# A change to a kernel

A Trainium2 kernel in raw Bass for eight cores. Each change is traced through the code before it is run; then its result is given, and at the end why.

## The inputs

From the reference program:

~~~python
D_MODEL = 1024
BATCH = 1
SEQ = 1024
DEPTH = 2
DEC_BATCH = 8
DEC_SEQ = 4
PAST_LEN = 4096
PAGE_SIZE = 128
D_CONV_A = D_MODEL // 2
D_CONV_B = D_MODEL // 2
CONV_A_WIDTH = 31
CONV_B_WIDTH = 3
N_HEADS = 8
Q_LORA = 384
KV_LORA = 256
QK_NOPE = 128
QK_ROPE = 64
V_DIM = 128
ROPE_THETA = 10000.0
SM_SCALE = (QK_NOPE + QK_ROPE) ** -0.5
Q_BLOCK = 128
D_FF = -(-8 * D_MODEL // (3 * 256)) * 256
N_CONV_LAYERS = (DEPTH + 1) // 2
N_MLA_LAYERS = DEPTH // 2
RMS_EPS = 1e-6
LN_EPS = 1e-5
kernel_name = "hybrid_conformer_shortconv_mla_decoder_step"
~~~

The reference program's inputs, by name, type and shape, before any split over the cores:

~~~text
x_prompt: float32 [1, 1024, 1024]
x_sample: float32 [8, 4, 1024]
state_conv_a: float32 [1, 8, 30, 512]
state_conv_b: float32 [1, 8, 2, 512]
cache_kv_latent: float32 [1, 320, 128, 256]
cache_k_rope: float32 [1, 320, 128, 64]
page_table: int32 [8, 32]
mix_pre_gain: float32 [2, 1024]
mix_post_gain: float32 [2, 1024]
ffn_pre_gain: float32 [2, 1024]
ffn_post_gain: float32 [2, 1024]
w_ffn_gate: float32 [2, 1024, 2816]
w_ffn_up: float32 [2, 1024, 2816]
w_ffn_down: float32 [2, 2816, 1024]
w_in_conv: float32 [1, 1024, 2560]
conv_a_w: float32 [1, 31, 512]
conv_a_b: float32 [1, 512]
ln_a_gain: float32 [1, 512]
ln_a_bias: float32 [1, 512]
conv_b_w: float32 [1, 3, 512]
w_out_conv: float32 [1, 1024, 1024]
w_in_mla: float32 [1, 1024, 704]
q_norm_gain: float32 [1, 384]
w_uq: float32 [1, 384, 1536]
kv_norm_gain: float32 [1, 256]
w_uk: float32 [1, 256, 8, 128]
w_uv: float32 [1, 256, 8, 128]
w_o_mla: float32 [1, 1024, 1024]
~~~

## The kernel

This version passes the check below. Parts that the changes do not touch are left out, as marked.

~~~python
from contextlib import ExitStack
import numpy as np
import concourse.bass as bass
from concourse import mybir
F32 = mybir.dt.float32
F32R = mybir.dt.float32r
I32 = mybir.dt.int32
U32 = mybir.dt.uint32
ALU = mybir.AluOpType
ACT = mybir.ActivationFunctionType
AX_X = mybir.AxisListType.X
CORES = 8
# ... lines 13 to 22 left out
PAIR, GW = 340, 348
ALL_GROUPS = [slice(0, PAIR), slice(PAIR, 2 * PAIR), slice(2 * PAIR, TOKENS)]
D = 1024
DC = D // P
# ... lines 27 to 42 left out
ROW_MIX_PRE, ROW_MIX_POST, ROW_FFN_PRE, ROW_FFN_POST = 0, 16, 32, 48
# ... lines 44 to 51 left out
def split_product(pe, out, w_hi, w_lo, x_hi, x_lo, chunks, part=None):
# ... lines 53 to 59 left out
        self.groups = groups
        self.widths = [s.stop - s.start for s in groups]
        self.gw, self.tokens = max(self.widths), groups[-1].stop
class Norm:
# ... lines 64 to 66 left out
        sem = lambda n: nc.alloc_semaphore(f"{n}_{tag}")
        half = max((unit[3] + 1) // 2 for unit in units) * c.gw
        squares, self.rstd = space or [ctx.enter_context(nc.sbuf_tensor(f"norm_{n}_{tag}", [P, size], F32))[:]
                                       for n, size in (("squares", 2 * half), ("rstd", c.gw))]
        self.squares = [squares[:, j * half:(j + 1) * half].rearrange("p (k n) -> p k n", n=c.gw) for j in range(2)]
        self.total = total or ctx.enter_context(nc.psum_tensor(f"total_{tag}", [P, c.gw], F32))
        self.ready = ready or (lambda eng, g: None)
# ... lines 74 to 77 left out
    def count(self, u, kind):
        kinds = ("pre", "late") if kind in ("pre", "late") else (kind,)
        return sum(unit[1] in kinds for unit in self.units[:u + 1])
# ... lines 81 to 97 left out
    def wait_unit(self, eng, u):
        kind = self.units[u][1]
        if kind == "plain":
            eng.wait_ge(self.scaled, u + 1)
        else:
            for part in (self.residual_pool, self.residual_dve) if kind == "post" else (self.lo_pool, self.lo_dve):
                eng.wait_ge(part, self.count(u, kind))
# ... lines 105 to 119 left out
        (first, rest), chunks = self.squares, self.units[u][3]
# ... lines 121 to 153 left out
    def scale(self, dve, u, between=lambda: None):
# ... lines 155 to 181 left out
    def share(self, eng, u, part):
# ... lines 183 to 189 left out
        elif kind in ("pre", "late"):
            if kind == "late" and col is not None:
                if part:
                    for i, done in enumerate((self.lo_pool, self.lo_dve)):
                        eng.wait_ge(self.hi_set, 2 * self.count(u, kind) - 1 + i)
                        for k in range(*self.shares(u)[i]):
                            ins = eng.scalar_tensor_tensor(out=c.lo[:, k, at], in0=dst[:, k, at], scalar=c.param[:, col + k:col + k + 1],
# ... lines 197 to 218 left out
class Stream:
    def __init__(self, nc, c, tag, views, slots, first=0, gains=lambda n: None, whole=lambda n: True, released=None):
        self.c, self.views, self.slots, self.first, self.gains, self.whole = c, views, slots, first, gains, whole
        self.released = released or (lambda n: (self.lo_set, self.whole_count(n)))
        sem = lambda n: nc.alloc_semaphore(f"weights_{n}_{tag}")
        self.landed = [sem(f"landed{r}") for r in range(len(c.raw))]
        self.hi_set, self.lo_set, self.folded = sem("hi"), sem("lo"), sem("folded")
# ... lines 226 to 229 left out
    def landed_count(self, n):
        return 16 * sum(len(self.copies(i)) for i in range(n, self.first - 1, -len(self.landed)))
# ... lines 232 to 243 left out
        eng.wait_ge(self.folded, sum(self.gains(i) is not None for i in range(self.first, n + 1)))
# ... lines 245 to 252 left out
    def low(self, pool, n):
        s, r = self.slots(n), n % len(self.landed)
        pool.wait_ge(self.hi_set, self.whole_count(n))
        pool.tensor_tensor(self.c.w_lo[s][:], self.c.raw[r][:], self.c.w_hi[s][:].bitcast(F32), ALU.subtract).then_inc(self.lo_set, 1)
# ... lines 257 to 259 left out
    def product(self, pe, out, n, c, g, part=None):
# ... lines 261 to 270 left out
RAW = 3
# ... lines 272 to 283 left out
LOAD_RING, LOAD_LEAD, SPREADS = 4, 1, 2
TILES = QT + 1
def front_stage(nc, c, t):
    mix = c.acc
    with ExitStack() as ctx:
        sb = lambda n, s, d=F32: ctx.enter_context(nc.sbuf_tensor(n, s, d))
        sem = lambda n: nc.alloc_semaphore(n)
        ps = lambda n, s: ctx.enter_context(nc.psum_tensor(n, s, F32))
# ... lines 292 to 300 left out
        mean, rstd = flat[:, rest:rest + GW], [flat[:, rest + (1 + g) * GW:rest + (2 + g) * GW] for g in range(GROUPS)]
# ... lines 302 to 305 left out
        done, taken = sem("projected"), sem("products_taken")
# ... lines 307 to 309 left out
        early_hi, silu_done = sem("first_mix_hi"), sem("ln_silu_done")
# ... lines 311 to 317 left out
        stream = Stream(nc, c, "conv", conv_and_out_views(t), lambda n: n % RAW if n < CONV_BLOCKS else OUT_SLOT[n - CONV_BLOCKS])
# ... lines 319 to 331 left out
        landed = [sem(f"rows{i}_landed") for i in range(LOAD_RING)]
# ... lines 333 to 338 left out
        normed, operand_hi, operand_lo = sem("rows_normed"), sem("normed_hi_set"), sem("normed_lo_set")
# ... lines 340 to 492 left out
        def _(act):
# ... lines 494 to 529 left out
            def silu(g):
                act.wait_ge(scaled, g + 1)
                for k in range(CC):
                    act.activation(mix[:, k, c.groups[g]], mix[:, k, c.groups[g]], ACT.Silu, bias=c.param[:, ROW_LN_B + k:ROW_LN_B + k + 1],
                                   scale=c.param[:, ROW_LN_G + k:ROW_LN_G + k + 1]).then_inc(silu_done, 1)
# ... lines 535 to 649 left out
        def _(dve):
# ... lines 651 to 703 left out
            def norm_rows(i):
# ... lines 705 to 709 left out
                for k in range(DC):
                    ins = dve.scalar_tensor_tensor(out=mix[:, k, at], in0=c.y[:, k, at], scalar=c.param[:, ROW_MIX_PRE + k:ROW_MIX_PRE + k + 1],
# ... lines 712 to 758 left out
def out_stage(nc, c, t):
# ... lines 760 to 765 left out
    with ExitStack() as ctx:
        sb = lambda n, s, d=F32: ctx.enter_context(nc.sbuf_tensor(n, s, d))
        sem = lambda n: nc.alloc_semaphore(n)
        more = [[sb(f"w_out_{n}{j}", [P, DC, P], F32R) for j in range(3)] for n in ("hi", "lo")]
# ... lines 770 to 774 left out
        done, taken, hi_set, lo_pool, lo_dve = sem("out_done"), sem("out_taken"), sem("mix_hi"), sem("mix_lo_pool"), sem("mix_lo_dve")
        turned, turned_kept, stored = sem("state_turned"), sem("state_kept"), c.stored
        def ready(eng, g):
            eng.wait_ge(taken, max(n for n, x in enumerate(tiles) if x[1] == g) + 1)
        norm = Norm(nc, ctx, c, "out0", [(G0, "post", c.acc, DC, ROW_MIX_POST, c.acc), (G0, "pre", c.y, DC, ROW_FFN_PRE, c.acc),
                                         (G1, "post", c.acc, DC, ROW_MIX_POST, c.acc)],
                    space=(squares[:], sb("out_rstd", [P, GW])[:]), ready=ready, folds=2)
        views, ffn = conv_and_out_views(t), ffn_views(t, 0)
        stream = Stream(nc, c, "out", lambda raw, n: views(raw, n) if n < CONV_BLOCKS + DC else ffn(raw, n - CONV_BLOCKS - DC),
                        lambda n: OUT_SLOT[n - CONV_BLOCKS] if n < CONV_BLOCKS + DC else FFN_FIRST_SLOTS[n - CONV_BLOCKS - DC], first=CONV_BLOCKS + 2,
                        gains=lambda n: ffn_gains(n - CONV_BLOCKS - DC) if n >= CONV_BLOCKS + DC else None)
# ... lines 786 to 862 left out
        def _(pool):
            def low(g):
                pool.wait_ge(hi_set, 2 * g - 1)
                pool.tensor_tensor(c.lo[:, 0:POOL, c.groups[g]], c.acc[:, 0:POOL, c.groups[g]], c.hi[:, 0:POOL, c.groups[g]].bitcast(F32),
                                   ALU.subtract).then_inc(lo_pool, 1)
# ... lines 868 to 896 left out
FFN_PAIRS = FC // 2
FIRST_UNIT, LAST_UNIT = 2, FC - 1
# ... lines 899 to 907 left out
    what, f = FFN_SEQ[n]
# ... lines 909 to 927 left out
        what, f = FFN_SEQ[n]
# ... lines 929 to 932 left out
class OwnQueries:
    PIECES = GROUPS + 1
    def __init__(self, nc, norm, c, own, stream, first, bank, space):
        sem = lambda n: nc.alloc_semaphore(f"own_{n}")
        self.norm, self.c, self.own, self.stream, self.first = norm, c, own, stream, first
# ... lines 938 to 944 left out
        own.acc, own.y_kept, self.rstd = places
        self.picked, self.done, self.root_picked = sem("tokens_picked"), sem("queries_done"), sem("inverse_roots_picked")
# ... lines 947 to 962 left out
    def pe(self, pe):
# ... lines 964 to 969 left out
        mm.then_inc(self.done, 1)
    def dve(self, dve):
        dve.wait_ge(self.done, 1)
        dve.wait_ge(self.root_picked, self.PIECES)
        dve.tensor_tensor(self.own.acc, self.bank, self.rstd.to_broadcast([P, QC, OWN_TOKENS]), ALU.mult)
HALF = DC // 2
LOW_K, HIGH_K = slice(0, HALF), slice(HALF, DC)
PARTS = ("A21", "A22", "S1", "A11", "S2", "A12", "S3", "S4")
SUM_PARTS = ("S2", "S1", "S3", "S4")
# ... lines 979 to 992 stand in the diff
    order = [(f, g) for g in range(G) for f in (0, 1)]
    at = {x: n for n, x in enumerate(order)}
    FIRST = len(order)
    def before(f, g):
        return at[f - 1, g] + 1
    def count(groups, f, g):
        return at[f, g] + 1 if f < FIRST_UNIT else FIRST + G * (f - FIRST_UNIT) + groups(f).index(g) + 1
    def silu_groups(f):
        return (G1, G0, LATE_GROUP) if f == LAST_UNIT else (LATE_GROUP, G0, G1)
    hidden_groups = silu_groups
    def split_groups(f):
# ... lines 1004 to 1007 left out
    LAST_DOWN = (FFN_PAIRS - 1) * DC * G
    with ExitStack() as ctx:
        sb = lambda n, s, d=F32: ctx.enter_context(nc.sbuf_tensor(n, s, d))
        sem = lambda n: nc.alloc_semaphore(n)
        ps = lambda n: ctx.enter_context(nc.psum_tensor(n, [P, 512], F32))
        hi_slots, lo_slots = c.w_hi, c.w_lo
        c.w_hi, c.w_lo = hi_slots + [sb("w_down_hi", [P, DC, P], F32R)], lo_slots + [sb("w_down_lo", [P, DC, P], F32R)]
        hidden = sb("hidden", [P, max(TOKENS, DC * OWN_TOKENS)])
# ... lines 1016 to 1020 left out
        gate_bank, up_bank, down_bank = [ps(f"gate_bank{g}") for g in range(G)], [ps(f"up_bank{g}") for g in range(G)], [ps(f"down_bank{j}") for j in range(2)]
        bank_a, bank_b, bank_c, side = gate_bank[G0], up_bank[G0], gate_bank[G1], up_bank[G1]
        gate_done, up_done, silu_done, hidden_set = sem("gate_done"), sem("up_done"), sem("silu_done"), sem("hidden_set")
        gate_scaled, silu_scaled = sem("gate_scaled"), sem("silu_scaled")
        hid_hi_set, hid_lo_set, down_done, down_added = sem("hidden_hi_set"), sem("hidden_lo_set"), sem("down_done"), sem("down_added")
        key_done, key_taken = sem("keys_done"), sem("keys_taken")
        part_hi, part_lo, weights_summed = sem("part_hi_set"), sem("part_lo_set"), sem("weights_summed")
# ... lines 1028 to 1033 stand in the diff
            eng.wait_ge(down_added, down_at[FFN_PAIRS - 1, DC - 1, g] + 1)
        units = [(g, "post", c.acc, DC, ROW_FFN_POST, c.acc) for g in range(G)] + [(g, "late", c.y, DC, None, c.y) for g in range(G)]
        LATE = G
        SUM_BEHIND = (4, 7, KEY_BLOCKS * G - 1)
        key_norm = Norm(nc, ctx, c, "key0", units, space, gate_bank[0], summed)
# ... lines 1039 to 1043 left out
        stream = Stream(nc, c, "ffn", ffn_views(t, 0), ffn_slot, first=2, gains=ffn_gains, whole=whole_block, released=released)
        BLOCKS = len(FFN_SEQ) + KEY_BLOCKS
        queries = OwnQueries(nc, key_norm, c, own, stream, BLOCKS, down_bank[0], hidden)
        block = ctx.enter_context(nc.Block())
        last_banks = down_bank + [bank_c, bank_b, side, up_bank[LATE_GROUP], gate_bank[LATE_GROUP]]
# ... lines 1049 to 1056 stand in the diff
            what, f = FFN_SEQ[n]
            if what == "down":
                if f < 2:
                    return (gate_done, up_done)[f], at[1, G - 1] + 1
                return down_done, f // 2 * DC * G
            return ()
        def unit_count(f, what):
            return len(UNIT) * (f - FIRST_UNIT) + unit_order(f).index(what) + 1
        def part_count(f, part):
            return len(PARTS) * (f - FIRST_UNIT) + PARTS.index(part) + 1
        def weight_sum_count(f, part):
            return len(WEIGHT_SUMS) * (f - FIRST_UNIT) + WEIGHT_SUMS.index(part) + 1
        def joined_count(f, what):
            return len(JOINED) * (f - FIRST_UNIT) + joined_order(f).index(what) + 1
        def token_sum_count(what):
            return TOKEN_SUMS.index(what) + 1
        def token_split_count(what):
            return TOKEN_SPLITS.index(what) + 1
# ... lines 1075 to 1084 left out
        pair0, pair1 = c.groups[G0], c.groups[G1]
# ... lines 1086 to 1089 left out
        b11, b12, b21, b22 = c.acc[:, LOW_K, pair0], c.acc[:, LOW_K, pair1], c.acc[:, HIGH_K, pair0], c.acc[:, HIGH_K, pair1]
# ... lines 1091 to 1095 left out
        def raw_part(part, f):
            gate, up = (c.raw[block_at[what, f] % RAW] for what in ("gate", "up"))
            return {"A11": gate[:, LOW_K, :], "A12": gate[:, HIGH_K, :], "A21": up[:, LOW_K, :], "A22": up[:, HIGH_K, :],
                    "S2": gate[:, LOW_K, :], "S4": gate[:, HIGH_K, :], "S3": up[:, LOW_K, :], "S1": up[:, HIGH_K, :]}[part]
        def part_place(part, f):
            if part in SUM_PARTS:
# ... lines 1102 to 1107 stand in the diff
                stream.load(sp, n)
            sp.wait_ge(unit_done, unit_count(LAST_UNIT, "P3"))
            for g in range(G):
                sp.dma_start(c.y[:, :, c.groups[g]], t["spill"][:, :, c.groups[g]]).then_inc(y_back[g], 16)
            for n in range(BLOCKS, BLOCKS + QC):
                stream.load(sp, n)
        @block.tensor
        def _(pe):
            def half(f, g, name, bank, used, done):
                stream.wait(pe, block_at[name, f])
# ... lines 1118 to 1120 left out
            def gate(f, g):
# ... lines 1122 to 1124 left out
            def down(n):
                q, m, g = down_tiles[n]
                slots = [ffn_slot(block_at["down", 2 * q + j]) for j in range(2)]
                stream.wait(pe, block_at["down", 2 * q + 1])
                pe.wait_ge(hid_lo_set, count(split_groups, 2 * q + 1, g))
                if n >= LAST_DOWN:
                    if n - LAST_DOWN >= len(last_banks):
                        pe.wait_ge(down_added, n - len(last_banks) + 1)
# ... lines 1133 to 1140 stand in the diff
                              lambda k: hid_hi[:, k, c.groups[g]], lambda k: hid_lo[:, k, c.groups[g]], 2).then_inc(down_done, 1)
            def operand(k, g):
                return (lambda j: c.hi[:, k, c.groups[g]][:, j, :]), (lambda j: c.lo[:, k, c.groups[g]][:, j, :])
            def token_sum(what):
                return (lambda j: sum_hi_at[what][:, j, :]), (lambda j: sum_lo_chunk(what, j))
            def product(f, part, x, bank, first=True, last=True):
                hi, lo = part_place(part, f)
# ... lines 1148 to 1154 left out
            def unit(f):
# ... lines 1156 to 1158 left out
                for what in unit_order(f):
# ... lines 1160 to 1173 left out
                    elif what == "P4":
                        if f == FIRST_UNIT:
                            pe.wait_ge(sum_lo, token_split_count("T4"))
                        pe.wait_ge(joined, joined_count(f, "U2"))
                        mm = product(f, "A22", token_sum("T4"), b)
                    elif what == "P5":
                        if f == FIRST_UNIT:
                            pe.wait_ge(silu_done, count(silu_groups, f - 1, G1))
                            pe.wait_ge(sum_lo, token_split_count("T1"))
                        else:
                            pe.wait_ge(hidden_set, count(hidden_groups, f - 1, G1))
                        mm = product(f, "S1", token_sum("T1"), cc)
                    elif what == "P7":
# ... lines 1187 to 1192 stand in the diff
                    elif what == "P3":
# ... lines 1194 to 1204 stand in the diff
            for f, g in order:
                if f == 0 and g:
                    norm.wait_group(pe, g)
                gate(f, g)
                if (f, g) == (0, 0):
# ... lines 1210 to 1225 left out
            for n, (b, g) in enumerate(key_tiles):
# ... lines 1227 to 1229 left out
                if n < len(key_banks):
                    pe.wait_ge(down_added, len(down_tiles))
                else:
                    pe.wait_ge(key_taken, n - len(key_banks) + 1)
                stream.product(pe, key_banks[n % len(key_banks)][:, 0:c.widths[g]], len(FFN_SEQ) + b, c, g).then_inc(key_done, 1)
                if n == 1:
                    key_norm.sum(pe, G - 1)
                if n in SUM_BEHIND:
                    key_norm.sum(pe, LATE + SUM_BEHIND.index(n))
            queries.pe(pe)
        @block.scalar
        def _(act):
# ... lines 1242 to 1247 stand in the diff
                    return
                act.wait_ge(gate_done, at[f, g] + 1)
                if f:
                    act.wait_ge(hid_lo_set, before(f, g))
                act.activation(hidden[:, c.groups[g]], gate_bank[g][:, 0:c.widths[g]], ACT.Silu).then_inc(silu_done, 1)
            def silu_in_place(f, g):
                act.wait_ge(joined, joined_count(f, ("C11", "C12")[g]))
                act.activation(hidden[:, c.groups[g]], hidden[:, c.groups[g]], ACT.Silu).then_inc(silu_done, 1)
            def split(f, g):
                act.wait_ge(hidden_set, count(hidden_groups, f, g))
                if f >= FIRST_UNIT:
                    act.wait_ge(down_done, f // 2 * DC * G)
                act.copy(hid_hi[:, f % 2, c.groups[g]], hidden[:, c.groups[g]]).then_inc(hid_hi_set, 1)
            def keep_first(f):
                act.wait_ge(unit_done, unit_count(f, "P1"))
                act.wait_ge(hid_lo_set, count(split_groups, f - 1, G0))
                act.copy(hidden[:, pair0], bank_a[:, 0:PAIR]).then_inc(first_kept, 1)
            def part_high(part, f):
                if part in SUM_PARTS:
                    act.wait_ge(weights_summed, weight_sum_count(f, part))
                    i = len(SUM_PARTS) * (f - FIRST_UNIT) + SUM_PARTS.index(part) - len(sum_ring)
                    if i >= 0:
# ... lines 1270 to 1288 stand in the diff
            norm.square(act, 0)
            high(block_at["gate", 1])
            high(block_at["up", 1])
            norm.root(act, 0)
            silu(0, 0)
# ... lines 1294 to 1299 left out
            silu(0, 1)
            norm.high(act, 2)
            split(0, 1)
            norm.square(act, 2)
            act.dma_start(t["spill"], c.y[:]).then_inc(y_spilled, 16)
            silu(1, 1)
            split(1, 1)
            norm.root(act, 2)
            for what in TOKEN_SPLITS:
                token_sum_high(what)
            silu(0, LATE_GROUP)
            split(0, LATE_GROUP)
            for part in ("A21", "A22", "S1", "A11"):
                part_high(part, FIRST_UNIT)
            silu(1, LATE_GROUP)
            for part in ("S2", "A12", "S3"):
                part_high(part, FIRST_UNIT)
# ... lines 1317 to 1335 stand in the diff
                    split(f, G1)
                else:
                    for g in split_groups(f):
                        split(f, g)
            f = LAST_UNIT
# ... lines 1341 to 1372 left out
        def _(pool):
            def part_low(part, f):
                hi, lo = part_place(part, f)
                pool.wait_ge(part_hi, part_count(f, part))
                pool.tensor_tensor(lo, raw_part(part, f), hi.bitcast(F32), ALU.subtract).then_inc(part_lo, 1)
            def low(what, f):
                stream.low(pool, block_at[what, f])
            low("gate", 1)
            low("up", 1)
# ... lines 1382 to 1387 stand in the diff
            pool.tensor_tensor(b11, b22, b11, ALU.add).then_inc(tokens_summed, 1)
            pool.wait_ge(tokens_summed, token_sum_count("T2"))
            pool.tensor_tensor(b21, b21, b11, ALU.subtract).then_inc(tokens_summed, 1)
            for part in PARTS[:PARTS.index("S4")]:
# ... lines 1392 to 1397 stand in the diff
                    part_low(part, f + 1)
            part_low("S4", LAST_UNIT)
            low("down", LAST_UNIT - 1)
            low("down", LAST_UNIT)
# ... lines 1402 to 1418 left out
        def _(dve):
            def scale_gate(f):
                part, n = c.groups[LATE_GROUP], c.widths[LATE_GROUP]
                if f < FIRST_UNIT:
# ... lines 1423 to 1429 stand in the diff
            def scale_silu(f):
                part, n = c.groups[LATE_GROUP], c.widths[LATE_GROUP]
                dve.wait_ge(silu_done, count(silu_groups, f, LATE_GROUP))
                dve.tensor_tensor(hidden[:, part], hidden[:, part], norm.rstd[:, 0:n], ALU.mult).then_inc(silu_scaled, 1)
            def multiply(f, g):
                up = up_bank[g][:, 0:c.widths[g]]
                if f >= FIRST_UNIT and g == G0:
                    dve.wait_ge(joined, joined_count(f, "C21"))
                    up = bank_b[:, 0:PAIR]
                elif f >= FIRST_UNIT and g == G1:
                    dve.wait_ge(joined, joined_count(f, "C22"))
                    up = bank_c[:, 0:PAIR]
                elif f >= FIRST_UNIT:
# ... lines 1443 to 1449 stand in the diff
                dve.tensor_tensor(hidden[:, c.groups[g]], up, hidden[:, c.groups[g]], ALU.mult).then_inc(hidden_set, 1)
            def low(f, g):
                dve.wait_ge(hid_hi_set, count(split_groups, f, g))
                dve.tensor_tensor(hid_lo[:, f % 2, c.groups[g]], hidden[:, c.groups[g]], hid_hi[:, f % 2, c.groups[g]].bitcast(F32),
# ... lines 1454 to 1460 stand in the diff
                    dve.wait_ge(hid_lo_set, count(split_groups, f - 1, G1))
                    ins = dve.tensor_tensor(second, b, first, ALU.add)
# ... lines 1463 to 1469 stand in the diff
                    ins = dve.tensor_tensor(second, cc, second, ALU.add)
                elif what == "C22":
                    dve.wait_ge(joined, joined_count(f, "U3"))
                    ins = dve.tensor_tensor(cc, cc, between, ALU.add)
                elif what == "C21":
                    dve.wait_ge(unit_done, unit_count(f, "P4"))
                    dve.wait_ge(joined, joined_count(f, "U3"))
                    ins = dve.tensor_tensor(b, b, between, ALU.add)
                elif what == "C11":
                    dve.wait_ge(unit_done, unit_count(f, "P2"))
                    dve.wait_ge(first_kept, f - FIRST_UNIT + 1)
                    ins = dve.tensor_tensor(first, a, first, ALU.add)
                else:
                    dve.wait_ge(unit_done, unit_count(f, "P3"))
                    dve.wait_ge(joined, joined_count(f, "W"))
                    ins = dve.tensor_tensor(second, d, second, ALU.add)
# ... lines 1486 to 1496 stand in the diff
                    dve.tensor_tensor(into, raw_part("S1", f), raw_part("A11", f), ALU.subtract).then_inc(weights_summed, 1)
                else:
                    dve.wait_ge(weights_summed, weight_sum_count(f, "S2"))
                    dve.tensor_tensor(into, raw_part("A12", f), raw_part("S2", f), ALU.subtract).then_inc(weights_summed, 1)
            def token_sum_low(what):
                dve.wait_ge(sum_hi, token_split_count(what))
                if what == "T3":
                    dve.wait_ge(norm.summed, 3)
                for k, lo in sum_lo_at[what]:
                    ins = dve.tensor_tensor(lo, sum_raw[what][:, k, :], sum_hi_at[what][:, k, :].bitcast(F32), ALU.subtract)
                ins.then_inc(sum_lo, 1)
            def add(n):
                q, m, g = down_tiles[n]
                dve.wait_ge(down_done, n + 1)
                out, part = c.acc[:, m, c.groups[g]], bank_of_down(n)[:, 0:c.widths[g]]
# ... lines 1512 to 1517 stand in the diff
                    dve.tensor_tensor(out, out, part, ALU.add).then_inc(down_added, 1)
            norm.fold(dve, 0)
            norm.scale(dve, 0, lambda: multiply(0, 0))
            norm.fold(dve, 1)
# ... lines 1522 to 1527 left out
            multiply(0, 1)
            norm.share(dve, 2, 1)
            low(0, 1)
            multiply(1, 1)
# ... lines 1532 to 1560 stand in the diff
                    multiply(f, G0)
                    join("C12", f)
                    low(f, G0)
                    multiply(f, G1)
                    low(f, G1)
# ... lines 1566 to 1577 left out
            f = LAST_UNIT
            for what in ("U2", "U3", "W", "C22", "C21", "C12"):
                join(what, f)
            multiply(f, G1)
            join("C11", f)
# ... lines 1583 to 1590 stand in the diff
                add(n)
                if n == LAST_DOWN + DC + 2:
                    key_norm.fold(dve, 0)
                if n == LAST_DOWN + DC + 4:
                    key_norm.scale(dve, 0)
# ... lines 1596 to 1623 left out
def latent_stage(nc, c, own, t, k):
    with ExitStack() as ctx:
        sb = lambda n, s, d=F32: ctx.enter_context(nc.sbuf_tensor(n, s, d))
        sem = lambda n: nc.alloc_semaphore(n)
# ... lines 1628 to 1714 left out
def query_stage(nc, c, own, t, k):
    RING = 6
    with ExitStack() as ctx:
        sb = lambda n, s, d=F32: ctx.enter_context(nc.sbuf_tensor(n, s, d))
        sem = lambda n: nc.alloc_semaphore(n)
# ... lines 1720 to 1725 left out
        consts, done, kept = sem("own_rope_consts"), sem("query_done"), {"act": sem("query_kept_act"), "dve": sem("query_kept_dve")}
# ... lines 1727 to 1821 left out
def attention_stage(nc, c, own, t, k):
    with ExitStack() as ctx:
        sb = lambda n, s, d=F32: ctx.enter_context(nc.sbuf_tensor(n, s, d))
        sem = lambda n: nc.alloc_semaphore(n)
        ps = lambda n, s: ctx.enter_context(nc.psum_tensor(n, s, F32))
# ... lines 1827 to 1886 left out
        def _(act):
# ... lines 1888 to 1894 left out
            def keep_out(g):
                act.wait_ge(out_turned, g + 1)
                for l in range(LC):
                    at = KV_LORA + l * P
                    ins = act.copy(own.o_lat[:, l, :, g * k.per:(g + 1) * k.per],
# ... lines 1900 to 1947 left out
def sample_stage(nc, c, own, t, k):
    PER = 4
# ... lines 1950 to 1953 left out
    with ExitStack() as ctx:
        sb = lambda n, s, d=F32: ctx.enter_context(nc.sbuf_tensor(n, s, d))
        sem = lambda n: nc.alloc_semaphore(n)
        ps = lambda n, s: ctx.enter_context(nc.psum_tensor(n, s, F32))
# ... lines 1958 to 2077 left out
        def keep(eng, who, copy, key, dst, view=lambda b: b[:]):
# ... lines 2079 to 2132 left out
def own_layer_stage(nc, c, t):
    RING = 4
    PAIRS = FC // 2
    PER = 3
    BANKS = -(-DC // PER)
    N = c.tokens
    HALF = DC // 2
    with ExitStack() as ctx:
        sb = lambda n, s, d=F32: ctx.enter_context(nc.sbuf_tensor(n, s, d))
        sem = lambda n: nc.alloc_semaphore(n)
        ps = lambda n, s: ctx.enter_context(nc.psum_tensor(n, s, F32))
        value = sb("own_value", [P, HEADS, N])
        w_gate, w_up = ([sb(f"w_{n}{s}", [P, DC, 2 * P]) for s in range(RING)] for n in ("gate", "up"))
        w_down = [sb(f"w_down{s}", [P, 2, D]) for s in range(RING)]
        hidden = [sb(f"own_hidden{s}", [P, N]) for s in range(2)]
        rows, squares = sb("out_rows", [P, 2, D]), sb("own_norm_squares", [P, DC, N])
        rstd, out_rstd, primer = sb("own_norm_rows", [P, N])[:], sb("out_norm_columns", [P, 2]), sb("root_primer", [P, 2])
        chunk_bank = [ps(f"chunks{b}", [P, PER, N]) for b in range(BANKS)]
        pair_bank = ps("own_pairs", [P, 4, 512])
        gate_bank, up_bank = [pair_bank[:, s, :] for s in (0, 1)], [pair_bank[:, s, :] for s in (2, 3)]
        total = ps("own_total", [P, 512])
        sample_total = chunk_bank[0][0:SAMPLE, 0, 0:1]
        landed = {n: [sem(f"w_{n}{s}_landed") for s in range(RING)] for n in ("gate", "up", "down")}
# ... lines 2156 to 2160 left out
        gate_scaled, silu_scaled = sem("own_gate_scaled"), sem("own_silu_scaled")
        gate_done, up_done, silu_done, hidden_set, down_done = (sem(f"own_{n}") for n in ("gate_done", "up_done", "silu_done", "hidden_set", "down_done"))
# ... lines 2163 to 2195 left out
        def _(pe):
# ... lines 2197 to 2226 left out
            def down(f):
# ... lines 2228 to 2232 left out
                for m in range(DC):
                    first, last = m % PER == 0, m == in_bank(m // PER).stop - 1
# ... lines 2235 to 2313 left out
        def _(dve):
            def gain_chunks(b, gain, squared, done):
                dve.wait_ge(squared, b + 1)
                for m in chunk_range(b):
                    ins = dve.tensor_scalar(c.acc[:, m, :], place(m), gain[m], None, ALU.mult)
# ... lines 2319 to 2358 left out
def trunk(nc, t):
# ... lines 2360 to 2362 left out
    with ExitStack() as ctx:
        sb = lambda n, s, d=F32: ctx.enter_context(nc.sbuf_tensor(n, s, d))
        c.ident, c.ones, c.eps = sb("ident_sb", [P, P]), sb("ones_sb", [P, P]), sb("rms_and_layer_eps", [P, 2])
        c.param = sb("params", [P, PARAM_ROWS])
        own.ident, own.ones, own.eps, own.param = c.ident, c.ones, c.eps, c.param
        c.acc = sb("summed", [P, DC, TOKENS])
# ... lines 2369 to 2372 left out
            c.hi, c.lo = (lsb(f"operand_{n}", [P, DC, TOKENS], F32R) for n in ("hi", "lo"))
            c.raw = [lsb(f"w_raw{j}", [P, DC, P]) for j in range(RAW)]
            c.w_hi, c.w_lo = ([lsb(f"w_{n}{j}", [P, DC, P], F32R) for j in range(RAW)] for n in ("hi", "lo"))
# ... lines 2376 to 2400 left out
            k.cache_landed = [nc.alloc_semaphore(f"cache_{n}_landed") for n in ("first", "second", "rope")]
# ... lines 2402 to 2406 left out
        own.acc = sb("own_summed", [P, DC, OWN_TOKENS])
# ... lines 2408 to 2450 left out
    split = ("x_prompt", "x_sample", "state_conv_a", "state_conv_b", "page_table")
# ... lines 2452 to 2479 left out
~~~

## The check

Each version is built for the chip and then run in the instruction-level simulator with its race detector on. The run must end, and the outputs must be finite and agree with the reference within bounds. A version can fail by a data race, a semaphore race, a deadlock, NaN or inf, wrong values, a read of memory that it has not written, or a refusal by the build. The simulator fills memory that was never written with NaN and refuses most reads of bytes that still belong to an earlier tile.

## Change 1, to the kernel above

~~~diff
--- before.py
+++ after.py
@@ -979,14 +979,15 @@
 WEIGHT_SUMS = ("S1", "S3", "S2", "S4")
 TOKEN_SUMS, TOKEN_SPLITS = ("T3", "T1", "T2", "T4"), ("T3", "T2", "T4", "T1")
 UNIT = ("P1", "P6", "P5", "P7", "G2U", "P4", "G2G", "P2", "P3")
+UNIT_AT_START = ("G2U", "G2G", "P1", "P6", "P5", "P7", "P4", "P2", "P3")
 UNIT_AT_END = ("P1", "P6", "P5", "P7", "G2U", "P4", "P3", "P2", "G2G")
 USED_BY = {"S2": "P6", "S1": "P5", "S3": "P7", "S4": "P3"}
-LAST_USE = {"A11": "G2G", "A21": "G2U", "A22": "P4", "A12": "P2"}
+USERS = {"A11": ("P1", "G2G"), "A21": ("G2U",), "A22": ("G2U", "P4"), "A12": ("G2G", "P2")}
 JOINED, JOINED_AT_END = ("U2", "U3", "W", "C22", "C21", "C11", "C12"), ("U2", "U3", "W", "C22", "C21", "C12", "C11")
 def joined_order(f):
     return JOINED_AT_END if f == LAST_UNIT else JOINED
 def unit_order(f):
-    return UNIT_AT_END if f == LAST_UNIT else UNIT
+    return UNIT_AT_END if f == LAST_UNIT else UNIT_AT_START if f == FIRST_UNIT else UNIT
 def ffn_stage(nc, c, own, t):
     G = GROUPS
     G0, G1, LATE_GROUP = range(G)
@@ -1028,6 +1029,7 @@
         tokens_summed, sum_hi, sum_lo = sem("tokens_summed"), sem("token_sum_hi_set"), sem("token_sum_lo_set")
         unit_done, first_kept, joined = sem("unit_product_done"), sem("first_product_kept"), sem("products_joined")
         y_spilled, y_back = sem("residual_spilled"), [sem(f"residual_back{g}") for g in range(G)]
+        normed, again_hi, again_pool, again_dve = sem("late_group_normed"), sem("late_hi_again"), sem("late_lo_again_pool"), sem("late_lo_again_dve")
         norm = Norm(nc, ctx, c, "ffn0", [(1, "pre", c.y, DC, ROW_FFN_PRE, c.acc), (2, "post", c.acc, DC, ROW_MIX_POST, c.acc),
                                          (2, "late", c.y, DC, ROW_FFN_PRE, c.y)], space, down_bank[0], folds=2)
         def summed(eng, g):
@@ -1049,8 +1051,9 @@
         key_banks = gate_bank[1:] + up_bank + down_bank[1:]
         key_tiles = [(b, g) for g in range(G) for b in range(KEY_BLOCKS)]
         block_at = {x: n for n, x in enumerate(FFN_SEQ)}
+        three = down_bank + [side]
         def bank_of_down(n):
-            return last_banks[(n - LAST_DOWN) % len(last_banks)] if n >= LAST_DOWN else down_bank[n % 2]
+            return last_banks[(n - LAST_DOWN) % len(last_banks)] if n >= LAST_DOWN else three[n % len(three)]
         def slot_free(n):
             if n >= len(FFN_SEQ):
                 return (((unit_done, unit_count(LAST_UNIT, UNIT_AT_END[-1])),) * 2 + ((down_done, len(down_tiles)),))[n - len(FFN_SEQ)]
@@ -1102,6 +1105,10 @@
                 return sum_ring[(len(SUM_PARTS) * (f - FIRST_UNIT) + SUM_PARTS.index(part)) % len(sum_ring)]
             s, k = (GATE_SLOT if part[1] == "1" else UP_SLOT), (LOW_K if part[2] == "1" else HIGH_K)
             return c.w_hi[s][:, k, :], c.w_lo[s][:, k, :]
+        def late_again(eng, k, highs, done):
+            eng.wait_ge(again_hi, highs)
+            late = c.groups[LATE_GROUP]
+            eng.tensor_tensor(c.lo[:, k, late], c.acc[:, k, late], c.hi[:, k, late].bitcast(F32), ALU.subtract).then_inc(done, 1)
         @block.sync
         def _(sp):
             for n in range(2, BLOCKS):
@@ -1133,8 +1140,11 @@
                     else:
                         pe.wait_ge(down_added, LAST_DOWN)
                         pe.wait_ge(hidden_set, count(hidden_groups, LAST_UNIT, (G0, G0, G1, G0, G1, LATE_GROUP, LATE_GROUP)[n - LAST_DOWN]))
-                elif n >= 2:
-                    pe.wait_ge(down_added, n - 1)
+                else:
+                    if n >= len(three):
+                        pe.wait_ge(down_added, n - len(three) + 1)
+                    if three[n % len(three)] is side:
+                        pe.wait_ge(joined, joined_count(2 * q + 2, "C12"))
                 cut = slice(m * P, (m + 1) * P)
                 flat = [[w[s][:].rearrange("p k n -> p (k n)")[:, cut] for s in slots] for w in (c.w_hi, c.w_lo)]
                 split_product(pe, bank_of_down(n)[:, 0:c.widths[g]], lambda k: flat[0][k], lambda k: flat[1][k],
@@ -1187,6 +1197,8 @@
                         if f == FIRST_UNIT:
                             pe.wait_ge(hidden_set, count(hidden_groups, f - 1, G1))
                             pe.wait_ge(sum_lo, token_split_count("T3"))
+                        elif f % 2:
+                            pe.wait_ge(down_added, f // 2 * DC * G)
                         else:
                             pe.wait_ge(joined, joined_count(f - 1, "C12"))
                         mm = product(f, "S3", token_sum("T3"), d)
@@ -1194,11 +1206,17 @@
                         pe.wait_ge(joined, joined_count(f, "U3"))
                         mm = product(f, "S4", operand(HIGH_K, G1), d)
                     elif what == "G2G":
-                        pe.wait_ge(gate_scaled, f)
+                        if f <= FIRST_UNIT + 1:
+                            pe.wait_ge(gate_scaled, f)
+                        else:
+                            pe.wait_ge(silu_done, count(silu_groups, f - 1, LATE_GROUP))
                         product(f, "A11", operand(LOW_K, LATE_GROUP), gate_late, True, False)
                         mm = product(f, "A12", operand(HIGH_K, LATE_GROUP), gate_late, False, True)
                     else:
                         pe.wait_ge(hidden_set, count(hidden_groups, f - 1, LATE_GROUP))
+                        if f == FIRST_UNIT + 1:
+                            pe.wait_ge(again_pool, 1)
+                            pe.wait_ge(again_dve, 1)
                         product(f, "A21", operand(LOW_K, LATE_GROUP), up_late, True, False)
                         mm = product(f, "A22", operand(HIGH_K, LATE_GROUP), up_late, False, True)
                     mm.then_inc(unit_done, 1)
@@ -1242,6 +1260,11 @@
             def high(n):
                 stream.high(act, n, *slot_free(n))
             def silu(f, g):
+                if g == LATE_GROUP and f > FIRST_UNIT:
+                    act.wait_ge(unit_done, unit_count(f, "G2G"))
+                    act.wait_ge(joined, joined_count(f, "C21"))
+                    act.activation(hidden[:, c.groups[g]], gate_bank[g][:, 0:c.widths[g]], ACT.Silu).then_inc(silu_done, 1)
+                    return
                 if g == LATE_GROUP:
                     act.wait_ge(gate_scaled, f + 1)
                     act.activation(hidden[:, c.groups[g]], hidden[:, c.groups[g]], ACT.Silu).then_inc(silu_done, 1)
@@ -1270,19 +1293,21 @@
                         act.wait_ge(unit_done, unit_count(FIRST_UNIT + i // len(SUM_PARTS), USED_BY[SUM_PARTS[i % len(SUM_PARTS)]]))
                     else:
                         act.wait_ge(y_spilled, 16)
+                        act.wait_ge(normed, 1)
                 else:
                     n = block_at["gate" if part[1] == "1" else "up", f]
                     act.wait_ge(stream.landed[n % RAW], stream.landed_count(n))
                     if f == FIRST_UNIT:
                         act.wait_ge(gate_done if part[1] == "1" else up_done, at[0, LATE_GROUP] + 1)
                     else:
-                        act.wait_ge(unit_done, unit_count(f - 1, LAST_USE[part]))
+                        act.wait_ge(unit_done, max(unit_count(f - 1, x) for x in USERS[part]))
                 act.copy(part_place(part, f)[0], raw_part(part, f)).then_inc(part_hi, 1)
             def token_sum_high(what):
                 act.wait_ge(tokens_summed, token_sum_count(what))
                 if what == "T2":
                     act.wait_ge(y_spilled, 16)
                     norm.wait_unit(act, 2)
+                    act.wait_ge(normed, 1)
                 if what == "T1":
                     act.wait_ge(up_done, at[1, G1] + 1)
                 act.copy(sum_hi_at[what], sum_raw[what]).then_inc(sum_hi, 1)
@@ -1317,19 +1342,24 @@
             high(block_at["down", 0])
             split(1, LATE_GROUP)
             for f in range(FIRST_UNIT, LAST_UNIT):
+                if f == FIRST_UNIT:
+                    silu(f, LATE_GROUP)
+                    for k in (LOW_K, HIGH_K):
+                        act.copy(c.hi[:, k, c.groups[LATE_GROUP]], c.acc[:, k, c.groups[LATE_GROUP]]).then_inc(again_hi, 1)
                 keep_first(f)
                 part_high("S4", f)
                 high(block_at["down", f - 1])
                 for part in ("A21", "A22", "S1", "A11"):
                     part_high(part, f + 1)
-                silu(f, LATE_GROUP)
-                part_high("S2", f + 1)
+                if f > FIRST_UNIT:
+                    silu(f, LATE_GROUP)
                 if f % 2:
                     split(f, LATE_GROUP)
+                part_high("S2", f + 1)
                 silu_in_place(f, G0)
-                part_high("A12", f + 1)
                 if f % 2:
                     split(f, G0)
+                part_high("A12", f + 1)
                 part_high("S3", f + 1)
                 silu_in_place(f, G1)
                 if f % 2:
@@ -1382,6 +1412,7 @@
             for u in range(3):
                 norm.share(pool, u, 0)
             norm.wait_unit(pool, 0)
+            norm.wait_unit(pool, 2)
             pool.tensor_tensor(b22, b22, b12, ALU.subtract).then_inc(tokens_summed, 1)
             pool.tensor_tensor(b12, b12, b11, ALU.subtract).then_inc(tokens_summed, 1)
             pool.wait_ge(tokens_summed, token_sum_count("T1"))
@@ -1392,6 +1423,8 @@
                 part_low(part, FIRST_UNIT)
             low("down", 0)
             for f in range(FIRST_UNIT, LAST_UNIT):
+                if f == FIRST_UNIT:
+                    late_again(pool, LOW_K, 1, again_pool)
                 part_low("S4", f)
                 low("down", f - 1)
                 for part in PARTS[:PARTS.index("S4")]:
@@ -1423,7 +1456,6 @@
                     dve.wait_ge(gate_done, at[f, LATE_GROUP] + 1)
                 else:
                     dve.wait_ge(unit_done, unit_count(f, "G2G"))
-                    dve.wait_ge(joined, joined_count(f, "C21"))
                 if f:
                     dve.wait_ge(hid_lo_set, count(split_groups, f - 1, LATE_GROUP))
                 dve.tensor_tensor(hidden[:, part], gate_bank[LATE_GROUP][:, 0:n], norm.rstd[:, 0:n], ALU.mult).then_inc(gate_scaled, 1)
@@ -1443,7 +1475,7 @@
                     dve.wait_ge(unit_done, unit_count(f, "G2U"))
                 else:
                     dve.wait_ge(up_done, at[f, g] + 1)
-                if g == LATE_GROUP:
+                if g == LATE_GROUP and f <= FIRST_UNIT:
                     dve.wait_ge(silu_scaled, f + 1)
                 else:
                     dve.wait_ge(silu_done, count(silu_groups, f, g))
@@ -1454,7 +1486,8 @@
                                   ALU.subtract).then_inc(hid_lo_set, 1)
             def join(what, f):
                 a, b, cc, d = (x[:, 0:PAIR] for x in (bank_a, bank_b, bank_c, side))
-                first, second, between = hidden[:, pair0], hidden[:, pair1], hidden[:, 2 * PAIR:3 * PAIR]
+                first, second = hidden[:, pair0], hidden[:, pair1]
+                between = b12[:, 0, :] if f == FIRST_UNIT else hidden[:, 2 * PAIR:3 * PAIR]
                 if what == "U2":
                     dve.wait_ge(unit_done, unit_count(f, "P6"))
                     dve.wait_ge(first_kept, f - FIRST_UNIT + 1)
@@ -1463,7 +1496,10 @@
                 elif what == "U3":
                     dve.wait_ge(unit_done, unit_count(f, "P7"))
                     dve.wait_ge(joined, joined_count(f, "U2"))
-                    dve.wait_ge(hid_lo_set, count(split_groups, f - 1, LATE_GROUP))
+                    if f == FIRST_UNIT:
+                        dve.wait_ge(sum_lo, len(TOKEN_SUMS))
+                    else:
+                        dve.wait_ge(hid_lo_set, count(split_groups, f - 1, LATE_GROUP))
                     ins = dve.tensor_tensor(between, d, second, ALU.add)
                 elif what == "W":
                     dve.wait_ge(unit_done, unit_count(f, "P5"))
@@ -1486,11 +1522,13 @@
                 ins.then_inc(joined, 1)
             def sum_weights(part, f):
                 into = raw_part(part, f)
-                ready = {"S1": "A22", "S3": "A11", "S2": "A11", "S4": "A12"}[part]
+                ready = {"S1": "A22", "S3": "A22", "S2": "A11", "S4": "A12"}[part]
                 dve.wait_ge(part_lo, part_count(f, ready))
                 if part == "S1":
                     dve.tensor_tensor(into, raw_part("A21", f), raw_part("A22", f), ALU.add).then_inc(weights_summed, 1)
                 elif part == "S3":
+                    n = block_at["gate", f]
+                    dve.wait_ge(stream.landed[n % RAW], stream.landed_count(n))
                     dve.tensor_tensor(into, raw_part("A11", f), raw_part("A21", f), ALU.subtract).then_inc(weights_summed, 1)
                 elif part == "S2":
                     dve.wait_ge(weights_summed, weight_sum_count(f, "S1"))
@@ -1512,6 +1550,8 @@
                 if q == 0:
                     norm.wait_group(dve, g)
                     dve.wait_ge(sum_lo, len(TOKEN_SUMS))
+                    dve.wait_ge(again_pool, 1)
+                    dve.wait_ge(again_dve, 1)
                     dve.tensor_copy(out, part).then_inc(down_added, 1)
                 else:
                     dve.wait_ge(down_added, down_at[q - 1, m, g] + 1)
@@ -1532,29 +1572,38 @@
             low(1, 1)
             norm.fold(dve, 2)
             norm.invert(dve, 2)
-            for what in TOKEN_SPLITS:
-                token_sum_low(what)
             scale_gate(0)
+            for k in range(DC):
+                ins = dve.scalar_tensor_tensor(out=c.acc[:, k, c.groups[LATE_GROUP]], in0=c.y[:, k, c.groups[LATE_GROUP]],
+                                               scalar=c.param[:, ROW_FFN_PRE + k:ROW_FFN_PRE + k + 1], in1=norm.rstd[:, 0:c.widths[LATE_GROUP]],
+                                               op0=ALU.mult, op1=ALU.mult)
+            ins.then_inc(normed, 1)
             scale_silu(0)
             multiply(0, LATE_GROUP)
             low(0, LATE_GROUP)
-            sum_weights("S1", FIRST_UNIT)
             scale_gate(1)
             scale_silu(1)
-            for part in ("S3", "S2"):
+            for what in ("T3", "T2"):
+                token_sum_low(what)
+            multiply(1, LATE_GROUP)
+            low(1, LATE_GROUP)
+            for part in ("S1", "S3", "S2"):
                 sum_weights(part, FIRST_UNIT)
-            multiply(1, LATE_GROUP)
+            for what in ("T4", "T1"):
+                token_sum_low(what)
             sum_weights("S4", FIRST_UNIT)
-            low(1, LATE_GROUP)
+            scale_gate(FIRST_UNIT)
+            scale_silu(FIRST_UNIT)
+            multiply(FIRST_UNIT, LATE_GROUP)
+            late_again(dve, HIGH_K, 2, again_dve)
             for f in range(FIRST_UNIT, LAST_UNIT):
                 for what in ("U2", "U3", "W", "C22", "C21"):
                     join(what, f)
-                sum_weights("S1", f + 1)
-                scale_gate(f)
-                scale_silu(f)
-                multiply(f, LATE_GROUP)
-                for part in ("S3", "S2"):
+                for part in ("S1", "S3"):
                     sum_weights(part, f + 1)
+                if f > FIRST_UNIT:
+                    multiply(f, LATE_GROUP)
+                sum_weights("S2", f + 1)
                 join("C11", f)
                 if f % 2:
                     low(f, LATE_GROUP)
@@ -1583,8 +1632,6 @@
             low(f, G1)
             multiply(f, G0)
             low(f, G0)
-            scale_gate(f)
-            scale_silu(f)
             multiply(f, LATE_GROUP)
             low(f, LATE_GROUP)
             for n in range(LAST_DOWN, len(down_tiles)):
~~~

### Trace

1. The hunks, in order.
- Order constants: `UNIT_AT_START` begins unit 2 with G2U and G2G; `LAST_USE` becomes `USERS`.
- Four new semaphores: `normed`, `again_hi`, `again_pool`, `again_dve`.
- `three = down_bank + [side]`: non-final down products rotate over three PSUM banks.
- `late_again`: rewrites `c.lo` for the late group from `c.acc` and `c.hi`.
- PE `down`: waits on `down_added` by three, and on `joined` when the bank is `side`.
- PE P7, G2G, G2U: new waits on `down_added`, `silu_done`, and `again_*`.
- ACT `silu`: for late f > 2 it reads the gate bank directly. `part_high` and `token_sum_high` gain `normed` waits. The loop is reordered, with a re-split of `c.hi` at f = 2.
- Pool: `norm.wait_unit(pool, 2)` and one `late_again`.
- DVE helpers: `scale_gate` loses the C21 wait; `multiply` changes its silu wait; `between` moves to `b12[:, 0, :]` at f = 2; U3, `sum_weights` and `add` waits change.
- DVE main sequence: `normed` writes of `c.acc` late; `sum_weights("S1", FIRST_UNIT)` moves from before `scale_gate(1)` to after `low(1, LATE_GROUP)`. The loop is reordered, and the tail loses `scale_gate(f)` and `scale_silu(f)`.

2. Unit counts. With FIRST_UNIT = 2, `unit_count(2,"G2U")` = 1, G2G = 2, P1 = 3, P3 = 9. Unit 3 uses `UNIT`: G2U = 9+5 = 14, G2G = 16, P2 = 17, P3 = 18. Every order holds the same nine names, so `len(UNIT)` stays the right stride. For A11 in unit 2, `max(unit_count(2,"P1"), unit_count(2,"G2G"))` = 3, which matters because P1 now comes after G2G. A12 gives max(2, 8) = 8. Both values cover the last reader.

3. The normed write. DVE writes `c.acc[:, k, late]` from `c.y`, the gain in `c.param` and `norm.rstd`. All are SBUF, fp32, 128 partitions, with a [P,1] scalar, and the shapes agree. Does DVE need its own wait for `rstd`? `scale_gate(0)`, just in front, reads the same `rstd`. `norm.invert` has a hidden body, so its wait cannot be read. `normed` reaches 1 on the last of the eight instructions, and ACT waits for it before T2's high part. Whether every hidden earlier reader of `c.acc` late has finished lies in left-out lines.

4. Does the front of the DVE order reach the first late product? DVE issues `scale_gate(0)`, which brings `gate_scaled` to 1, then the normed writes, then `scale_silu(0)`. ACT goes through `token_sum_high` for T3, T2, T4, T1, with T2's `normed` already met. It then runs `silu(0, LATE_GROUP)`. The T waits rest on Pool's `tokens_summed`. Pool's added `wait_unit(pool, 2)` needs `lo_pool` and `lo_dve`, and DVE's share of unit 2 stands earlier, at `norm.share(dve, 2, 1)`. No circle is visible there. `multiply(0, LATE)` feeds ACT's `split(0, LATE_GROUP)`, which feeds `low(0, LATE)`. This section advances.

5. The next DVE instructions. `scale_gate(1)` waits on `gate_done` and on `hid_lo_set` from `low(0, LATE)`, so it completes and `gate_scaled` = 2. Then `scale_silu(1)` runs:
`dve.wait_ge(silu_done, count(silu_groups, f, LATE_GROUP))`.
`order` is (0,0),(1,0),(0,1),(1,1),(0,2),(1,2), so for f = 1 < FIRST_UNIT the count is `at[1, 2] + 1` = 6. The first five increments belong to silu of the first five pairs. The sixth is ACT's `silu(1, LATE_GROUP)`.

6. Can ACT reach that silu? The ACT lines after `split(0, LATE_GROUP)` are outside every hunk and printed in full:
`for part in ("A21", "A22", "S1", "A11"): part_high(part, FIRST_UNIT)`
`silu(1, LATE_GROUP)`
A21 and A22 wait on landed weights and `up_done`. S1 is in `SUM_PARTS`, so it takes
`act.wait_ge(weights_summed, weight_sum_count(f, part))`.
`WEIGHT_SUMS.index("S1")` = 0, so the value is 1.

7. Who raises `weights_summed` to 1? All printed increments are in DVE's `sum_weights`, a function local to the DVE block. For FIRST_UNIT the new order is `scale_gate(1)`, `scale_silu(1)`, lows of T3 and T2, `multiply(1, LATE_GROUP)`, `low(1, LATE_GROUP)`, then `for part in ("S1", "S3", "S2")`. The first `sum_weights` is behind `scale_silu(1)`. The removed line `sum_weights("S1", FIRST_UNIT)` stood in front of `scale_gate(1)`, and that placement supplied ACT's value 1.

The circle: ACT holds at S1 for `weights_summed` ≥ 1 (now 0) and cannot issue `silu(1, LATE_GROUP)`. DVE holds in `scale_silu(1)` for `silu_done` ≥ 6 (now 5) and cannot issue `sum_weights`. ScalarE and VectorE queues are strict FIFO by the Trainium skill's PSUM page, so neither can pass its wait.

8. Could a different instruction release either side? Could the sixth `silu_done` come earlier from an unseen ACT line? Lines 1294 to 1299 stand before `silu(0, 1)`. The sixth count names the (1, late) silu, which needs `gate_scaled` ≥ 2. DVE gives 2 only after `low(0, LATE)`, which needs ACT's `split(0, LATE_GROUP)`, which is later on ACT than those hidden lines. The printed call is therefore the only place it can stand. The ring wait in `part_high` for S1 (`i < 0`: `y_spilled`, `normed`) is met and does not matter. The circle stands on every schedule.

9. The other engines. Pool's `part_low("S1", 2)` waits for `part_hi` ≥ 3, which is held at 2. PE needs `part_lo` values and `hidden_set` from `multiply(1, LATE)` before G2U. Both stop too.

10. Later places, briefly.
- At f = 2, `between` = `b12[:, 0, :]` is 340 wide and matches PAIR. Its last readers are covered by `sum_lo` ≥ 4 for the low parts.
- `three` banks: n = 2 uses `side` and waits on C12 of unit 2, then P7 of unit 3 waits on `down_added` ≥ 24, which is 1·8·3.
- Late group, f = 3: G2U waits on `again_pool` and `again_dve`, whose writers follow `again_hi` values 1 and 2. ACT's re-split comes behind `silu(2, LATE)`, hence behind G2G of unit 2 through `gate_scaled` = 3, so those reads are over.

None of these is reached.

11. Weighing. The hold between `part_high("S1", 2)` on ACT and `scale_silu(1)` on DVE is certain from counts 1 and 6, and comes before any product of unit 2. Race risks in the hidden norm lines are only possible ones. The forecast is a deadlock.

Verdict before the run: it deadlocks (chance of passing: 3 in 100).

### Result

The version deadlocked.

~~~text
DeadlockException: Deadlock detected!
simulate(): machine quiescent with 18 timeline(s) still parked — deadlock:
  core 0 I-10160: parked on SemWait { wait: SyncWait { sync_type: semaphore, id: 115, ant_name: Some("weights_summed"), wait_mode: sem_ge_imm, wait_value: Some(1), wait_reg: None }, receive_overhead_ns: 4 }
  core 0 I-11190: parked on SemWait { wait: SyncWait { sync_type: semaphore, id: 113, ant_name: Some("part_hi_set"), wait_mode: sem_ge_imm, wait_value: Some(3), wait_reg: None }, receive_overhead_ns: 35 }
  core 0 I-11678: parked on SemWait { wait: SyncWait { sync_type: semaphore, id: 103, ant_name: Some("silu_done"), wait_mode: sem_ge_imm, wait_value: Some(6), wait_reg: None }, receive_overhead_ns: 7 }
[cut]
~~~

## Trying a fix

Step 7 found this fault: ACT is parked on `weights_summed` 1, DVE on `silu_done` 6, Pool on `part_hi_set` 3. One more pair must turn too: `low(1, LATE_GROUP)` needs a split behind ACT's S2 and S3. ACT therefore has to finish the late group before weight parts, as DVE now does.

~~~diff
--- before.py
+++ after.py
@@ -1335,11 +1335,11 @@
             silu(0, LATE_GROUP)
             split(0, LATE_GROUP)
+            silu(1, LATE_GROUP)
+            split(1, LATE_GROUP)
             for part in ("A21", "A22", "S1", "A11"):
                 part_high(part, FIRST_UNIT)
-            silu(1, LATE_GROUP)
             for part in ("S2", "A12", "S3"):
                 part_high(part, FIRST_UNIT)
             high(block_at["down", 0])
-            split(1, LATE_GROUP)
             for f in range(FIRST_UNIT, LAST_UNIT):
                 if f == FIRST_UNIT:
~~~

`scale_gate(1)` now frees ACT's silu, its sixth `silu_done` frees `scale_silu(1)`, and `multiply(1, LATE_GROUP)` frees the split that `low(1, LATE_GROUP)` needs. DVE then reaches all three weight sums, which ACT awaits only afterwards. The order of silus and of splits is kept, so no count shifts, and no space is added. The main risk is a second fault in the loop, the shared `side` bank or the repeated late operand, hidden until now. Chance of passing: 72 in 100.

The patched version passed the check.

The pass confirms that both circles are gone and that no further fault stood behind them in the simulator; it was not run on a chip. The patch cures the fault and keeps VectorE's new order. It changes ScalarE's order instead: A21, A22, S1 and A11 of the first unit are now split only after the late group's second silu and split, and S2, A12, S3 and the first down block only after that split. The two moves were not tested apart. The try's "has to" is too strong, because VectorE is the other place to mend: `sum_weights("S1", FIRST_UNIT)` could go back in front of `scale_gate(1)`, and the sums of S3 and S2 in front of `low(1, LATE_GROUP)`. That would break both circles but take back part of the change's new order, and it was not run.

## Why change 1 failed

The deciding rule is in-order issue: an engine that waits cannot reach the increment behind its wait. The strict FIFO of ScalarE and VectorE comes from the PSUM page of the Trainium skill. Before the change, S1 was summed ahead of `scale_gate(1)`, and S3 and S2 ahead of `low(1, LATE_GROUP)`; that order protected the same ScalarE lines. The skill's page on debugging hangs lists unsatisfiable waits as a cause, so a chip would hang too (not run).

The trace in hindsight. The forecast was right. Steps 5 to 7 decided it, and step 9's count for Pool also agrees with the message. Step 8's "(`i < 0`...)" rests on the unprinted length of `sum_ring`; it does not matter, since the `weights_summed` wait comes first. Step 3 left the norm's hidden waits open; the patched version passes with them as they are. The trace missed the second link, `low(1, LATE_GROUP)` on `split(1, LATE_GROUP)`, but the circle it found suffices. It named no second fault, and the patched version showed none.

To carry over. When a producer is moved later on one in-order engine, list every wait now in front of it and check that the other engine issues the matching increments before it waits for that producer.
